# A change to a kernel

A Trainium2 kernel in raw Bass. Each change is traced through the code before it is run; then its result is given, and at the end why.

## The inputs

From the reference program:

~~~python
D_MODEL = 1024
BATCH = 1
SEQ = 2048
DEPTH = 1
DEC_BATCH = 8
DEC_SEQ = 16
PAST_LEN = 4096
CHUNK = 64
POOL_WINDOWS = (2, 4, 8, 16)
POOL_PAST = max(POOL_WINDOWS) - 1
POOL_WIDTH = D_MODEL // 4
POOL_GROUP = POOL_WIDTH // len(POOL_WINDOWS)
CONV_WIDTH = 3 * D_MODEL // 8
CONV_K = 31
SCONV_WIDTH = D_MODEL - POOL_WIDTH - CONV_WIDTH
SCONV_K = 3
MIX_WIDTH = POOL_WIDTH + CONV_WIDTH + SCONV_WIDTH
IN_WIDTH = POOL_WIDTH + 2 * CONV_WIDTH + 3 * SCONV_WIDTH
D_FF = -(-8 * D_MODEL // (3 * 256)) * 256
EPS = 1e-6
kernel_name = 'hybrid_pool_conv_streaming_step'
_drawn_inputs = setup_inputs
def setup_inputs(seed: int = 0) -> dict:
    key = jax.random.key(seed)
    ks = jax.random.split(key, 25)
    f32 = jnp.float32
    def nrm(k, shape, s):
        return jax.random.normal(k, shape, f32) * s
    D = D_MODEL
    return {
        'x_prompt': nrm(ks[0], (BATCH, SEQ, D), 1.0),
        'x_sample': nrm(ks[1], (DEC_BATCH, DEC_SEQ, D), 1.0),
        'c_prompt': nrm(ks[2], (BATCH, D), 1.0),
        'c_sample': nrm(ks[3], (DEC_BATCH, D), 1.0),
        'state_pool': nrm(ks[4], (DEPTH, DEC_BATCH, POOL_PAST, POOL_WIDTH), 1.0),
        'state_conv': nrm(ks[5], (DEPTH, DEC_BATCH, CONV_K - 1, CONV_WIDTH), 0.5),
        'state_sconv': nrm(ks[6], (DEPTH, DEC_BATCH, SCONV_K - 1, SCONV_WIDTH), 1.0),
        'w_ada': nrm(ks[7], (DEPTH, D, 6 * D), 0.5 * D ** -0.5),
        'b_ada': nrm(ks[8], (DEPTH, 6 * D), 0.02),
        'g_pre_mix': 1.0 + nrm(ks[9], (DEPTH, D), 0.05),
        'g_post_mix': 1.0 + nrm(ks[10], (DEPTH, D), 0.05),
        'g_pre_ffn': 1.0 + nrm(ks[11], (DEPTH, D), 0.05),
        'g_post_ffn': 1.0 + nrm(ks[12], (DEPTH, D), 0.05),
        'w_in': nrm(ks[13], (DEPTH, D, IN_WIDTH), D ** -0.5),
        'w_pool': nrm(ks[14], (DEPTH, len(POOL_WINDOWS), POOL_GROUP, POOL_GROUP), POOL_GROUP ** -0.5),
        's_pool': 1.0 + nrm(ks[15], (DEPTH, POOL_WIDTH), 0.05),
        'w_dw': nrm(ks[16], (DEPTH, CONV_K, CONV_WIDTH), CONV_K ** -0.5),
        'b_dw': nrm(ks[17], (DEPTH, CONV_WIDTH), 0.02),
        'ln_g': 1.0 + nrm(ks[18], (DEPTH, CONV_WIDTH), 0.05),
        'ln_b': nrm(ks[19], (DEPTH, CONV_WIDTH), 0.02),
        'w_sc': nrm(ks[20], (DEPTH, SCONV_K, SCONV_WIDTH), SCONV_K ** -0.5),
        'w_out': nrm(ks[21], (DEPTH, MIX_WIDTH, D), MIX_WIDTH ** -0.5),
        'w_gate': nrm(ks[22], (DEPTH, D, D_FF), D ** -0.5),
        'w_up': nrm(ks[23], (DEPTH, D, D_FF), D ** -0.5),
        'w_down': nrm(ks[24], (DEPTH, D_FF, D), D_FF ** -0.5),
    }
def setup_inputs(seed=0):
    import zlib
    import numpy as np
    out = dict(_drawn_inputs(seed))
    spreads = {}
    factors = {'g_post_mix': 3.474,
     'g_pre_ffn': 2.9,
     'g_post_ffn': 4.042,
     's_pool': 7.748,
     'b_dw': 8.0,
     'ln_g': 7.315,
     'ln_b': 37.401}
    for name, (base, spread) in spreads.items():
        noise = np.random.default_rng([zlib.crc32(name.encode()), seed]).standard_normal(out[name].shape)
        drawn = base * np.exp(spread * noise) if base else spread * noise
        out[name] = __import__('jax').numpy.asarray(drawn.astype(out[name].dtype))
    for name, factor in factors.items():
        out[name] = (out[name] * factor).astype(out[name].dtype)
    return out
~~~

## The kernel

This version passes the check below. Parts that the changes do not touch are left out, as marked.

~~~python
from contextlib import ExitStack
import concourse.bass as bass
from concourse import mybir
F32 = mybir.dt.float32
F32R = mybir.dt.float32r
BF16 = mybir.dt.bfloat16
ALU = mybir.AluOpType
ACT = mybir.ActivationFunctionType
P = 128
D = 1024
KD = D // P
T_SAMPLE, T_PROMPT = 128, 2048
SEQS, STEPS = 8, 16
TILES = (T_SAMPLE + T_PROMPT) // P
TB = 4
NT = [2, 3, 4, 4, 4]
NB = len(NT)
T0 = [sum(NT[:b]) for b in range(NB)]
assert sum(NT) == TILES
N = TB * P
RUNS = NT[0] * P // STEPS
EPS = 1e-6
ALIGN, OPERAND = 64, 1024
ROWS = 1 + SEQS
C_PAD, STRIPS = 32, 4
BIAS = C_PAD * (STRIPS - 1) + ROWS
MOD_K = BIAS + 1
WINDOWS = (2, 4, 8, 16)
PAST = max(WINDOWS) - 1
NPOOL, NCONV, NSC = 2, 3, 3
TAPS, STAPS = 31, 3
HIST, SHIST = TAPS - 1, STAPS - 1
NMIX = NPOOL + NCONV + NSC
FF = 2816
WSUM = N + 16
NF = FF // P
PAIRS = NF // 2
HALF = N // 2
KH = KD // 2
PRODUCTS = [("A11", "11", "A"), ("S2", "T2", "B"), ("S1", "T1", "C"), ("S3", "T3", "B"),
            ("A12", "21", "A"), ("S4", "22", "C"), ("A22", "T4", "B")]
NPROD = len(PRODUCTS)
QUARTERS = ["A11", "A12", "A21", "A22"]
SUMS = ["S2", "S4", "S3", "S1"]
# ... lines 45 to 56 stand in the diff
ORDER = [("a", 0), ("g", 0), ("a", 1), ("g", 1), ("a", 2), ("g", 2), ("h", 0), ("c", 0), ("b", 0),
         ("h", 1), ("c", 1), ("b", 1), ("h", 2), ("c", 2), ("b", 2), ("x", 0), ("x", 1)]
NIN = len(ORDER)
SLOT = {"a": 0, "g": 3, "h": 6, "c": 9, "b": 12}
COL0 = {"x": 0, "a": 256, "g": 640, "h": 1024, "b": 1408, "c": 1792}
Y = [("h", 0), ("g", 0), ("g", 1), ("h", 1), ("h", 2), ("a", 0), ("a", 1), ("a", 2)]
Y_ROW = {"g": 0, "a": NPOOL, "h": NPOOL + NCONV}
HIGH = {("h", 0): ("c", 0), ("h", 1): ("c", 1), ("h", 2): ("c", 2),
        ("a", 0): ("b", 1), ("a", 1): ("b", 2), ("a", 2): ("b", 0)}
NY1 = NPOOL + NSC
RING = 5
G_RING = 3
G_LAND = 4
LEAD = 3
EARLY = 6
PRE = 2 * KD
GROUPS = PRE // STRIPS
PART_READ = {part: GROUPS + 1 + n for n, part in enumerate((3, 4, 2, 5))}
PART_ROW = (0, 1, 2, 0, 1, 0)
FOURS = [6, 7, 8, 9, 4, 5, 10, 11]
FOUR_IN = {4: 0, 9: 1, 14: 2}
FOUR_BETWEEN = {1: 3, 6: 4}
FOUR_EARLY = {0: 5, 1: 6, 2: 7}
STREAM = [("in", 0, j_) for j_ in range(NIN)]
STREAM += [("in", 1, j_) for j_ in range(EARLY)]
for c_ in range(NB):
    STREAM += [("out", c_, k_) for k_ in range(NMIX)]
    if c_ + 1 < NB:
        STREAM += [("in", c_ + 1, j_) for j_ in range(0 if c_ else EARLY, NIN)]
    if c_:
        STREAM += [("dn", c_ - 1, k_) for k_ in range(NF)]
    if sliced(c_):
        STREAM += [("sg", c_, p_, i_) for p_ in range(PAIRS) for i_ in range(NPROD)]
    else:
        STREAM += [("gu", c_, m_, i_) for m_ in range(NF) for i_ in range(2)]
STREAM += [("dn", NB - 1, k_) for k_ in range(NF)]
TOTAL = len(STREAM)
PARTS0, PARTS1 = 4, RING
H_SLOTS = 14
PRE_PLACE, PRE_END = [H_SLOTS, 8, H_SLOTS + 4, H_SLOTS + 8], H_SLOTS + 12
def group_under(n):
    return max(g + 1 for g in range(GROUPS) if PRE_PLACE[g] <= H_SLOTS + n < PRE_PLACE[g] + STRIPS)
WARM = (10, 2, 1)
def whole(n):
    return n < PARTS0 or PARTS1 <= n < NIN
def splits(n):
    return sum(not whole(i) for i in range(n + 1))
UNIT = {key: n for n, key in enumerate(STREAM)}
# ... lines 105 to 118 left out
NORMS = [("M", 0), ("M", 1), ("F", 0)]
RES = [("mix", 0)]
for c_ in range(1, NB):
    if c_ + 1 < NB:
        NORMS.append(("M", c_ + 1))
    NORMS.append(("F", c_))
    RES += [("mix", c_), ("ffn", c_ - 1)]
RES.append(("ffn", NB - 1))
CHUNKS_AFTER = {0: [0, 1], 1: [2], 2: [3], 3: [4], 4: [5], 5: [6], 6: [7]}
STATS_AT = [14, 14, 6, 6]
VAR_BEHIND = [4, 4, 2, 2]
ROW_AT = [17, 16, 8]
IN_FIRST, IN_BETWEEN, IN_EARLY, IN_OUT = 7, 1, 10, 2
IN_PROJ = [None, (6, 4), (3, 5), (3, 5), (3, 5)]
IN_DOWN = [None, 1, 2, 3]
IN_GATE_UP = [6, 4, 1, 1]
HEAD = 8
F_AFTER = {12: (0, 1), 13: (2, 3), 14: (4, 5), 15: (6, 7)}
ADA_PAIR = (0, 1, 0, 0, 1, 1)
C_ID, C_EPS, C_NHALF = 0, P, P + TB
C_END = C_NHALF + TB
E_ONES, E_CNT = 0, P
E_FOLD = E_CNT + NPOOL * PAST
E_END = E_FOLD + ROWS
Q_G1, Q_G2, Q_SP, Q_WDW, Q_BDW, Q_LG, Q_LB, Q_WSC = 0, 8, 16, 18, 18 + 93, 114, 117, 120
Q_END = Q_WSC + 9
class Steps:
    def __init__(self, sem):
        self.sem, self.n = sem, 0
    def step(self, instruction):
        instruction.then_inc(self.sem, 1)
        self.n += 1
        return self.n
def norm(kind, b):
    return NORMS.index((kind, b))
def tiles_before_norm(q):
    return sum(NT[b] for _, b in NORMS[:q])
def by_channel(q):
    return NORMS[q][0] == "M" and NORMS[q][1] >= 2
def loads_before_norm(q):
    return sum(NT[b] for kind, b in NORMS[:q] if kind == "M" and b < 2)
def turned(q):
    return NORMS[q][0] == "F" and NORMS[q][1] >= 1
def normalised(q):
# ... lines 163 to 171 stand in the diff
MOD_AT = ({0: (0, 1), 1: (2, 3), 2: (4, 5), 3: (6, 7)}, {12: (0, 1, 2), 13: (3, 4, 5), 14: (6, 7)})
HIGH_AT = ({4: ("11",), 5: ("21",), 6: ("22",), 9: ("T1",), 10: ("T3",), 11: ("T2",), 13: ("T4",)},
           {14: ("11",), 15: ("21", "22"), 17: ("T1",), 18: ("T3",), 19: ("T2",), 20: ("T4",)})
LOW_AT = ({5: ("11", "+T1"), 6: ("21", "+T3"), 7: ("22", "+T2"), 8: ("+T4",), 10: ("T1",), 11: ("T3",), 12: ("T2",), 14: ("T4",)},
          {15: ("11", "+T1"), 16: ("21", "+T3", "22", "+T2"), 17: ("+T4",), 18: ("T1",), 19: ("T3",), 20: ("T2",), 21: ("T4",)})
TERMS = {"T1": ("12", "11"), "T3": ("22", "12"), "T2": ("22", "T1"), "T4": ("21", "T2")}
SUM_ORDER = ["T1", "T3", "T2", "T4"]
def by_combos(q):
    return NORMS[q][0] == "F" and sliced(NORMS[q][1])
def combos_before(q):
    return sum(by_combos(i) for i in range(q))
def h_before(q):
    return KD * sum(not by_combos(i) for i in range(q))
def pair_at(b, p):
    return PAIRS * sum(sliced(i) for i in range(b)) + p
def g_store(b, i):
    slot, n = 0, 0
    slots = 2 if sliced(b) else G_LAND
    for b_ in range(b + 1):
        for i_ in range(PAIRS if sliced(b_) else NF):
            if (b_, i_) > (b, i):
                break
            n += i_ % (2 if sliced(b_) else G_LAND) == i % slots
    return i % slots, 16 * n
def turns(q):
    return sum(turned(i) for i in range(q))
def turned_tiles(q):
    return sum(NT[NORMS[i][1]] for i in range(q) if turned(i))
def tiles_before_res(r):
    return sum(NT[b] for _, b in RES[:r])
def tile_order(r):
    kind, b = RES[r]
    return {2: [0, 1], 3: [1, 0, 2] if kind == "ffn" else [0, 1, 2], 4: [0, 3, 1, 2] if kind == "ffn" else [0, 1, 2, 3]}[NT[b]]
BY_TILE = [r for r in range(len(RES)) if sliced(RES[r][1])]
def tile_ends(r, i):
    return (TB - 1) * BY_TILE.index(r) + i + 1
def res_tile(r, t):
    return tiles_before_res(r) + tile_order(r).index(t) + 1
def res_all(r):
    return tiles_before_res(r + 1)
def evac_count(b, j):
    return NIN * b + j + 1
# ... lines 214 to 217 left out
def build(nc, x_all, x_cols, c_all, consts, consts_a, cols, gpost, b_ada, w_ada, w_mix, w_pool, w_gu, w_dn,
# ... lines 219 to 221 left out
    with ctx:
# ... lines 223 to 390 left out
        sums_stored = sem("sums_stored")
# ... lines 392 to 468 left out
        def in_bank(b, j):
            if b == 1 and j == NIN - 1:
# ... lines 471 to 481 left out
            if by_channel(q):
                return x_chunk(k)
            return h_f[:, k % 2, :]
        def turned_chunk(q, k):
            return xt[:, 0:NT[NORMS[q][1]], k * P:(k + 1) * P]
        def by_tile(ap):
            return ap.rearrange("p (t m) -> p t m", m=P)
        def x_chunk(k):
            return xt[:, :, :].rearrange("p t d -> p (t d)").rearrange("p (k n) -> p k n", k=KD)[:, k, :]
        def norm_row(b):
            return ps[:, stat_bank(b - 1, 2), 0:N]
        def gu_bank(m, i):
            return (6 if m % 2 else 0) + i
        block = ctx.enter_context(nc.Block())
        @block.sync
        def _(sp):
            def source(n):
                key = STREAM[n]
                if key[0] == "in":
                    return w_mix[key[2]]
                if key[0] == "out" and Y[key[2]][0] == "g":
                    return w_fold[Y[key[2]][1]]
                if key[0] == "out":
                    return w_mix[NIN + key[2]]
                if key[0] == "gu":
                    return w_gu[2 * key[2] + key[3]]
                if key[0] == "sg":
                    part = PRODUCTS[key[3]][0]
                    return w_sums[key[2], SUMS.index(part)] if part in SUMS else w_quarter[key[2], QUARTERS.index(part)]
                return w_dn[key[2]]
            def load(*key):
                n = UNIT[key]
                if n >= RING:
                    sp.wait_ge(w_used, last_in_slot(n) + 1 if n != WIDER + RING else n - RING + 1)
                    if n == WIDER + RING:
                        sp.wait_ge(z_ready, NCONV * 2)
                        sp.wait_ge(states_stored, 48)
                else:
                    sp.wait_ge(pre_used, group_under(n))
                if key[0] == "out" and key[1] == 0 and Y[key[2]][0] == "g":
                    p = Y[key[2]][1]
# ... lines 523 to 530 stand in the diff
            def load_quarters(p):
                if p:
                    sp.wait_ge(sums_stored, 16 * p)
                else:
                    sp.wait_ge(h_lo_ready, h_before(norm("F", 0)))
                    sp.wait_ge(fold_stored[0], 16)
                    sp.wait_ge(fold_stored[1], 16)
                sp.dma_start(s_stage[:, :, :], w_quarter[p].rearrange("q p d -> p q d")).then_inc(quarters_landed, 16)
            def load_g(b, k):
                at, w = NF * b + k, NT[b] * P
                if k == 0:
                    for i in range(2 if sliced(b) else G_LAND):
                        n = (PAIRS if sliced(b) else NF) - 1 - i
                        if b < NB - 1:
                            sp.wait_ge(g_stored[g_store(b, n)[0]], g_store(b, n)[1])
                    if b != NB - 2:
                        sp.wait_ge(turn_landed, 16 * STRIPS * STRIPS * turns(norm("F", min(b + 1, NB - 1)) + 1))
                if b == NB - 1 and k % 2 == 0:
                    sp.wait_ge(g_stored[g_store(b, k // 2)[0]], g_store(b, k // 2)[1])
                if at >= G_LAND:
                    sp.wait_ge(g_lo_ready, at - G_LAND + 1)
                sp.dma_start(down_rings(b)[0][:, at % G_LAND, 0:w], g_mem[b % 2, k, :, 0:w]).then_inc(gf_landed[at % G_LAND], 16)
            def load_x(b):
                for t in range(NT[b]):
                    sp.dma_start(xt[:, t, :], x_v[:, T0[b] + t, :]).then_inc(x_landed, 16)
            def load_res(src, b):
                for t in range(NT[b]):
                    sp.dma_start(xr[:, t, :], src[:, T0[b] + t, :]).then_inc(res_landed, 16)
            def store(dst, kind, b):
                sp.wait_ge(res_tiles, res_all(RES.index((kind, b))))
                sp.dma_start(dst[:, T0[b]:T0[b] + NT[b], :], xr[:, 0:NT[b], :]).then_inc(stored, 16)
            def wait_stored(kind, b):
                sp.wait_ge(stored, 16 * (RES.index((kind, b)) + 1))
            sp.dma_start(c_sb[:, :, :], c_all).then_inc(c_landed, 16)
            load_x(0)
            sp.dma_start(con[:, :], consts).then_inc(ident_landed, 16)
            sp.dma_start(col[:, :], cols).then_inc(const_landed, 16)
            for i in range(STRIPS):
                sp.dma_start(pre[:, PRE_PLACE[i // STRIPS] + i % STRIPS, :], w_ada[i]).then_inc(pre_landed[0], 16)
            sp.dma_start(mod[BIAS:MOD_K, :, :], b_ada[:, 0:3]).then_inc(bias_landed[0], 16)
            sp.dma_start(con_a[:, :], consts_a).then_inc(const_landed, 16)
            for i in range(STRIPS, PRE):
                if i == PRE - STRIPS:
                    for j in range(PARTS0):
                        load("in", 0, j)
                sp.dma_start(pre[:, PRE_PLACE[i // STRIPS] + i % STRIPS, :], w_ada[i]).then_inc(pre_landed[i // STRIPS], 16)
            def load_four(f):
                if f >= 2:
                    sp.wait_ge(four_used, f - 1)
                for i in range(STRIPS):
                    sp.dma_start(four_place(f, i), w_ada[STRIPS * FOURS[f] + i]).then_inc(four_landed[f], 16)
            for j in range(PARTS0, NIN):
# ... lines 583 to 601 left out
                if j == 13:
                    for p in range(NPOOL):
                        sp.dma_start(fold[:, p, :], w_mix[NIN + Y.index(("g", p))]).then_inc(fold_landed, 16)
# ... lines 605 to 618 left out
            def turn_back(b, pieces):
                q, n = norm("F", b), NT[b]
                if 0 in pieces:
                    sp.wait_ge(turn_full, turned_tiles(q + 1))
                for i in pieces:
                    a, s = divmod(i, STRIPS)
                    src = strips(turn_of(b)[:, 0:n, :].rearrange("p t (k m) -> p (t k) m", k=KD), a)[:, :, C_PAD * s:C_PAD * (s + 1)]
                    dst = strips(xt[:, 0:n, :].rearrange("p t (k m) -> p (t k) m", k=KD), s)[:, :, C_PAD * a:C_PAD * (a + 1)]
                    sp.dma_start(dst, src).then_inc(turn_landed, 16)
# ... lines 628 to 631 left out
                sp.wait_ge(gates_stored, 16 * (i + 1))
                sp.dma_start((gate1, gate2)[i][:, :], gates[i, 0:1, :].to_broadcast([P, D])).then_inc(gate_landed[i], 16)
                for q in range(SEQS):
                    sp.dma_start((gate1_first, gate2_first)[i][q * STEPS:(q + 1) * STEPS, :],
                                 gates[i, q + 1:q + 2, :].to_broadcast([STEPS, D])).then_inc(gate_landed[i], 16)
            def store_states(last):
                b = NB - 1 if last else 0
                sp.wait_ge(z_ready, NCONV * (b + 1))
                sp.wait_ge(pooled_ready, NPOOL * (b + 1))
                sp.wait_ge(yc_ready, NSC * (b + 1))
                n = NT[b] * P
                for src, dst in (((xa[:, :, n:n + PAST], o_pool_p), (u[:, :, n:n + HIST], o_conv_p),
                                  (su[:, :, n:n + SHIST], o_sconv_p)) if last else
                                 ((xa_s[:, :, :, :], o_pool_s), (u_s[:, :, 0:SEQS, :], o_conv_s),
                                  (su_s[:, :, 0:SEQS, :], o_sconv_s))):
                    sp.dma_start(dst, src).then_inc(states_stored, 16)
            for c in range(NB):
                for k in range(NMIX):
                    load("out", c, k)
                    if c == 0 and k == 1:
                        sp.wait_ge(four_used, len(FOURS))
                        for i, dst in enumerate((gate1, gate2)):
                            sp.dma_start(dst[0:ROWS, :], gpost[i:i + 1, :].to_broadcast([ROWS, D])).then_inc(gpost_landed, 16)
                        load_res(x_v, 0)
                    if c == 0 and k == NMIX - 2:
                        store_gate(0)
                if c + 1 < NB:
                    for j in range(0 if c else EARLY, NIN):
                        load("in", c + 1, j)
                        if c == 0 and j == EARLY:
                            load_gate(0)
                        if c == 0 and j == NIN - 3:
                            store_gate(1)
                        if c == 0 and j == NIN - 1:
                            load_gate(1)
                        if c == 0 and j == EARLY + 2:
                            store_states(False)
                        if j == 12:
                            store(x1_v, "mix", c)
                        if j == 15 and c:
                            wait_stored("mix", c)
# ... lines 673 to 679 stand in the diff
                        load_g(c - 1, k)
                        if c == NB - 1 and k == 11:
                            store(x1_v, "mix", c)
                        if c == NB - 1 and k == 14:
                            wait_stored("mix", c)
# ... lines 685 to 691 stand in the diff
                            load("sg", c, m, i)
                    else:
                        load("gu", c, m, 0)
                        load("gu", c, m, 1)
                    if m == (2 if sliced(c) else 4) and c + 2 < NB:
                        if by_combos(norm("F", c)):
                            sp.wait_ge(c_lo_ready, NPROD * (combos_before(norm("F", c)) + 1))
                        elif turned(norm("F", c)):
                            sp.wait_ge(h_lo_ready, h_before(norm("F", c) + 1))
                        else:
                            sp.wait_ge(t_full, KD * transposed(norm("F", c) + 1))
                            sp.wait_ge(states_stored, 16 * 3)
                        if c:
                            sp.wait_ge(res_tiles, res_all(RES.index(("ffn", c - 1))))
                        sp.dma_start(xt[:, :, :].rearrange("p t d -> p (t d)"), x_cols[c]).then_inc(cols_landed, 16)
                    if m == (3 if sliced(c) else 7) and c:
                        store(y_v, "ffn", c - 1)
                    if m == (4 if sliced(c) else 9):
                        if c:
                            wait_stored("ffn", c - 1)
                        else:
                            wait_stored("mix", 0)
                            sp.wait_ge(xn_ready, normalised(norm("F", 0) + 1))
                        if c + 2 < NB:
                            for t in range(NT[c + 2]):
                                sp.dma_start(xr[:, t, :], x_v[:, T0[c + 2] + t, :]).then_inc(sq_landed, 16)
                        else:
                            load_res(*((x_v, c + 1) if c + 1 < NB else (x1_v, c)))
                    if m == (8 if sliced(c) else 17) and c + 2 < NB:
                        sp.wait_ge(x_ssq, tiles_before_norm(norm("M", c + 2) + 1))
                        load_res(x_v, c + 1)
                    if m == (8 if sliced(c) else 15) and c == NB - 2:
                        store_states(True)
            for k in range(NF):
                load("dn", NB - 1, k)
                load_g(NB - 1, k)
            r = RES.index(("ffn", NB - 1))
            for t in tile_order(r)[:-1]:
                sp.wait_ge(res_tiles, res_tile(r, t))
                sp.dma_start(y_v[:, T0[NB - 1] + t, :], xr[:, t, :]).then_inc(stored, 16)
# ... lines 732 to 739 left out
        def _(pe):
# ... lines 741 to 744 left out
            def ada_group(g):
                if g >= 2:
                    pe.wait_ge(ada_read, g - 1)
                pe.wait_ge(pre_landed[g], 16 * STRIPS)
                for k in range(KD):
                    strip = C_PAD * (k % STRIPS)
                    out = ps[strip:strip + C_PAD, ada_bank(g), :].rearrange("p (a n) -> p a n", a=STRIPS)
                    last = nc.tensor.matmul(out, c_s[:, k, :], pre[:, PRE_PLACE[g]:PRE_PLACE[g] + STRIPS, k * P:(k + 1) * P],
                                            start=k < STRIPS, stop=k >= STRIPS, tile_position=(0, strip),
                                            skip_group_check=True)
                last.then_inc(pre_used, 1)
            def ada_units(f):
                q = FOURS[f]
                g, k0 = STRIPS * q // KD, STRIPS * q % KD
# ... lines 759 to 762 left out
                pe.wait_ge(four_landed[f], 16 * STRIPS)
                for h in range(2):
                    for i in range(STRIPS):
                        strip = C_PAD * i
                        last = nc.tensor.matmul(ps[strip:strip + C_PAD, 2 + 2 * ADA_PAIR[g] + h, :], c_s[:, k0 + i, :],
                                                four_place(f, i)[:, 512 * h:512 * h + 512], start=k0 == 0,
                                                stop=k0 + STRIPS == KD, tile_position=(0, strip), skip_group_check=True)
# ... lines 770 to 845 left out
            def project(b, j):
# ... lines 847 to 861 left out
                by_columns(n, ps[:, in_bank(b, j), 0:w], q, w, j == (PARTS0 if b == 0 else 0), b == 1 and j == NIN - 1)
            def by_rows(r, tiles, units, before=None):
                for t in tiles:
                    for n, high, low, first, end, parts, count in units:
                        c, bank = slice(t * P, (t + 1) * P), sum_bank(r, t)
                        if first and before is not None:
# ... lines 868 to 871 left out
                        for st, mv, one, two in ((high, high_of(n), first, False), (high, low_of(n), False, False),
# ... lines 873 to 880 left out
            def mix_out(c, k):
                n, r = UNIT["out", c, k], RES.index(("mix", c))
                def before(t):
# ... lines 884 to 888 left out
                    elif sliced(c - 1):
                        last = pair_at(c - 1, PAIRS - 1) + 1
# ... lines 891 to 910 left out
            def down(b, ks):
                r, units = RES.index(("ffn", b)), []
                rings = down_rings(b)
                for k in ks:
                    at = NF * b + k
                    units.append((UNIT["dn", b, k], rings[1][:, at % G_RING, :], rings[2][:, at % G_RING, :], k == 0, k == NF - 1,
                                  g_lo_ready, at + 1))
                def before(t):
                    bank = sum_bank(r, t)
                    if b == NB - 1:
                        last = pair_at(b, PAIRS - 1) + 1
# ... lines 922 to 930 left out
                    else:
                        pe.wait_ge(mix_read, res_all(r - 1))
                        if bank == 0:
                            pe.wait_ge(evac_done, evac_count(b + 2, NIN - 1))
# ... lines 935 to 938 left out
            def product(b, p, i):
                n, at = UNIT["sg", b, p, i], pair_at(b, p)
                combo_at, f = COMBOS.index(PRODUCTS[i][1]), norm("F", b)
                for g in range(2):
                    if p == 0 and i < 3 and g == 0:
# ... lines 944 to 948 left out
                        if not sliced(b - 1) and bank == 0:
                            pe.wait_ge(evac_done, evac_count(b + 1, NIN - 1))
# ... lines 951 to 975 left out
            def gate_up(b, m):
                q, w = norm("F", b), NT[b] * P
                for i in range(2):
                    n = UNIT["gu", b, m, i]
                    if m >= 2:
                        pe.wait_ge(g_ready if i else silu_ready, ff_count(b, m - 2))
                    elif m == 0 and b == 0:
                        pe.wait_ge(evac_done, evac_count(1, NIN - 2))
                    elif m == 0 and b + 1 < NB:
                        pe.wait_ge(evac_done, evac_count(b + 1, NIN - 2 + i))
# ... lines 986 to 1045 left out
            for j in range(PARTS0, NIN):
# ... lines 1047 to 1052 left out
            pe.wait_ge(evac_done, evac_count(0, NIN - 1))
# ... lines 1054 to 1072 left out
            for c in range(NB):
                for k in range(NMIX):
                    mix_out(c, k)
                if c + 1 < NB:
                    for j in range(0 if c else EARLY, NIN):
# ... lines 1078 to 1081 left out
                        if c == 0:
                            for ch in F_AFTER.get(j, ()):
# ... lines 1084 to 1087 left out
                for m in range(PAIRS if sliced(c) else NF):
# ... lines 1089 to 1105 left out
        def _(act):
# ... lines 1107 to 1110 left out
            def ahead(*key):
                n = UNIT[key] + LEAD
# ... lines 1113 to 1142 left out
            def mix_squares(kind, b):
# ... lines 1144 to 1146 left out
                for i, t in enumerate(tile_order(r)):
                    if r in BY_TILE and i < NT[b] - 1:
                        act.wait_ge(tile_done, tile_ends(r, i))
                    else:
                        act.wait_ge(w_used, UNIT[("out", b, NMIX - 1) if kind == "mix" else ("dn", b, NF - 1)] + 1)
# ... lines 1152 to 1155 left out
            def modulate(q, k):
# ... lines 1157 to 1165 left out
                elif turned(q):
                    act.wait_ge(turn_landed, 16 * STRIPS * STRIPS * turns(q + 1))
# ... lines 1168 to 1181 left out
            def h_split(q, k):
                w = NT[NORMS[q][1]] * P
                act.wait_ge(t_read, KD * q + k + 1)
                if by_channel(q) and k == 0:
                    b = NORMS[q][1]
                    act.wait_ge(w_used, UNIT[("sg", b - 2, PAIRS - 1, NPROD - 1) if sliced(b - 2) else ("gu", b - 2, NF - 1, 1)] + 1)
                if q == norm("F", 0):
                    act.wait_ge(*((h_free, k + 1) if k < KD - 1 else (w_used, UNIT["in", 1, NIN - 1] + 1)))
                if turned(q):
                    b = NORMS[q][1]
                    act.wait_ge(w_used, UNIT["in", b + 1, NIN - 1] + 1)
# ... lines 1193 to 1263 left out
            def hidden_high(b, k):
# ... lines 1265 to 1267 left out
                if at >= G_RING:
                    b0, k0 = divmod(at - G_RING, NF)
                    act.wait_ge(w_used, UNIT["dn", b0, k0] + 1)
                nc.scalar.activation(g_hi[:, at % G_RING, 0:w], gf[:, at % G_LAND, 0:w], ACT.Copy).then_inc(g_hi_ready, 1)
            def store_sums(key):
                if key in SUMS_KEPT_AT:
                    p = SUMS_KEPT_AT[key]
                    act.wait_ge(sums_made, p + 1)
                    nc.scalar.dma_start(w_sums[p].rearrange("q p d -> p q d"), s_stage[:, :, :]).then_inc(sums_stored, 16)
# ... lines 1277 to 1285 left out
            def combo_high(q, name):
                b, first = NORMS[q][1], NPROD * combos_before(q)
                if name == "11":
                    act.wait_ge(t_read, KD * (q + 1))
                    act.wait_ge(w_used, UNIT[("in", b + 1, NIN - 1) if b + 1 < NB else ("sg", b - 1, PAIRS - 1, NPROD - 1)] + 1)
                    if b == SUMMED + 1:
                        act.wait_ge(sums_stored, 16 * PAIRS)
# ... lines 1293 to 1295 left out
            def first_copies(b, p):
                n, at = UNIT["sg", b, p, 0], pair_at(b, p)
# ... lines 1298 to 1351 left out
            for j in range(NIN):
# ... lines 1353 to 1375 left out
                    ada_out(FOURS[5] // 2)
            spread_ones()
            ada_out(FOURS[7] // 2)
            mean_out(0)
            for i in range(NY1):
                y_split(0, i)
            centred_squares(0)
            ahead("in", 1, 3)
            evacuate(1, 3)
            var_out(0)
            ahead("in", 1, 4)
            evacuate(1, 4)
            conformer_out(0)
            ahead("in", 1, 5)
            evacuate(1, 5)
            for c in range(NB):
                for k in range(NMIX):
                    ahead("out", c, k)
                    store_sums(("out", c, k))
                    if k == 0 and c:
                        if sliced(c - 1):
                            store_pair(c - 1, PAIRS - 1)
                        else:
                            store_chunk(c - 1, NF - 1)
                    if 0 < c < NB - 1:
                        for ch in CHUNKS_AFTER.get(k, []):
                            modulate(norm("M", c + 1), ch)
                            h_split(norm("M", c + 1), ch)
                    elif c and k >= NMIX - G_RING:
                        hidden_high(c - 1, k - (NMIX - G_RING))
                if c + 1 < NB:
                    j0 = 0 if c else EARLY
                    for j in range(j0, NIN):
                        if j == j0:
                            mix_squares("mix", c)
                        ahead("in", c + 1, j)
                        store_sums(("in", c + 1, j))
                        if c == 0 and j == NIN - 1:
                            for ch in range(KD):
                                h_split(norm("F", 0), ch)
                        evacuate(c + 1, j)
# ... lines 1417 to 1426 stand in the diff
                            hidden_high(c - 1, j - (NIN - 2))
                if c:
                    if c + 1 == NB:
                        mix_squares("mix", c)
                    for k in range(NF):
                        ahead("dn", c - 1, k)
                        store_sums(("dn", c - 1, k))
                        if k + 2 < NF and (k or c < NB - 1):
                            hidden_high(c - 1, k + 2)
                        if c + 1 == NB and k == 4:
                            for i, t in enumerate(tile_order(RES.index(("mix", c)))):
                                x_square(norm("F", c), t, i)
                        if c + 1 == NB and k == 6:
                            for t in range(NT[c]):
                                x_normalise(norm("F", c), t)
                        if sliced(c):
                            for ch in MOD_AT[c == NB - 1].get(k, ()):
                                modulate(norm("F", c), ch)
                            for name in HIGH_AT[c == NB - 1].get(k, ()):
                                combo_high(norm("F", c), name)
                        else:
                            for ch in f_chunks(c, k):
                                modulate(norm("F", c), ch)
                                h_split(norm("F", c), ch)
                if c:
                    mix_squares("ffn", c - 1)
                for m in range(PAIRS if sliced(c) else NF):
                    for i in range(NPROD if sliced(c) else 0):
                        ahead("sg", c, m, i)
                        if i == 0:
                            if m:
                                silu_21(c, m - 1)
                            first_copies(c, m)
                        elif i == 2 and m:
                            store_pair(c, m - 1)
                        elif i == 4:
                            silu_22(c, m)
                            silu_11(c, m)
                        elif i == 6:
                            silu_12(c, m)
                        if c + 1 < NB:
# ... lines 1468 to 1483 left out
                    if sliced(c):
                        if m == PAIRS - 1:
                            silu_21(c, m)
                    else:
                        for i in range(2):
                            ahead("gu", c, m, i)
                        if m == STATS_AT[c] + VAR_BEHIND[c] - 1:
                            sum_split(c + 1, 3)
                        act.wait_ge(w_used, UNIT["gu", c, m, 0] + 1)
# ... lines 1493 to 1501 left out
                        store_sums(("gu", c, m))
# ... lines 1503 to 1521 left out
            store_pair(NB - 1, PAIRS - 1)
            for k in range(NF):
                if k + LEAD < NF:
                    ahead("dn", NB - 1, k)
# ... lines 1526 to 1578 left out
        def _(dve):
# ... lines 1580 to 1597 left out
            def ahead(*key):
                n = UNIT[key] + LEAD
# ... lines 1600 to 1632 left out
            def turn_tile(b, t):
                q = norm("F", b)
                dve.wait_ge(xn_ready, normalised(q + 1))
                if t == 0 and b < NB - 1:
                    for i in range(2 if sliced(b - 1) else G_LAND):
                        slot, n = g_store(b - 1, (PAIRS if sliced(b - 1) else NF) - 1 - i)
# ... lines 1639 to 1641 left out
                if t == 0:
                    dve.wait_ge(turn_landed, 16 * STRIPS * STRIPS * turns(q))
# ... lines 1644 to 1673 left out
            def add_first(out, b, p, i, g, done):
                at = pair_at(b, p)
                dve.wait_ge(r1_ready, 2 * at + 1 + g)
                dve.wait_ge(*((w_used, UNIT["sg", b, p, i] + 1) if g else (gate_full, NPROD * at + i + 1)))
                tt(out, chain(i, g), r1[:, at % 2, g, :], ALU.add).then_inc(done, 1)
            def behind_product(b, p, i):
# ... lines 1680 to 1690 left out
                elif i == 4:
# ... lines 1692 to 1697 left out
                    dve.wait_ge(w_used, UNIT["sg", b, p, i] + 1)
                    tt(g_quad(p, 0, 0), chain(4, 1), s11[:, :], ALU.mult).then_inc(g11_ready, 1)
                elif i == 5:
                    for g in range(2):
                        dve.wait_ge(u2_ready, 2 * at + g + 1)
                        dve.wait_ge(*((w_used, UNIT["sg", b, p, i] + 1) if g else (gate_full, NPROD * at + i + 1)))
# ... lines 1704 to 1753 left out
            def mixing(b):
                first = b == 0
                c0 = P if first else 0
# ... lines 1757 to 1763 left out
                def runs(ap):
                    return ap.rearrange("p (s t) -> p s t", t=STEPS) if first else ap
                def tokens(kind, j):
                    return runs(pslot(kind, j)[:, 0:w])
                def conv_in(j, k):
                    return u_s[:, j, :, k:k + STEPS] if first else u[:, j, k:k + w]
                def short_in(j, k):
                    return su_s[:, j, :, k:k + STEPS] if first else su[:, j, k:k + w]
                def keep_history(buf, j, n_hist, src=None):
                    own.step(nc.vector.tensor_copy(buf[:, j, 0:n_hist], buf[:, j, np_:np_ + n_hist] if src is None else src))
                def glu(j):
# ... lines 1775 to 1777 left out
                    if first:
# ... lines 1779 to 1786 left out
                def tap(j, k, at):
                    z = src = raw_in("a", j)
                    if first:
# ... lines 1790 to 1805 left out
                def short_conv(j):
# ... lines 1807 to 1810 left out
                    if first:
# ... lines 1812 to 1826 left out
                    if b < NB - 1:
                        keep_history(su, j, SHIST, su_s[:, j, RUNS - 1, STEPS:] if first else None)
# ... lines 1829 to 1845 left out
                def pooling(c):
# ... lines 1847 to 1851 left out
                    if first:
# ... lines 1853 to 1867 left out
                    if first:
# ... lines 1869 to 1914 left out
                if b < NB - 1:
                    dve.wait_ge(z_ready, NCONV * (b + 1))
                    if first:
                        dve.wait_ge(four_used, len(FOURS) - 1)
                    for j in range(NCONV):
                        keep_history(u, j, HIST, u_s[:, j, RUNS - 1, STEPS:] if first else None)
# ... lines 1921 to 1932 left out
            def sum_z(b):
                dve.wait_ge(z_ready, NCONV * (b + 1))
                dve.wait_ge(evac_done, evac_count(b, NIN - 1))
# ... lines 1936 to 1986 left out
            for j in range(NIN):
# ... lines 1988 to 1997 left out
                advance(mixer, IN_EARLY)
            finish(mixer)
            ahead("in", 1, 2)
            centre(0)
            y_rest(0, 0, NY1)
            ahead("in", 1, 3)
            mixer = mixing(1)
            advance(mixer, 5)
            normalise(0)
            ahead("in", 1, 4)
            dve.wait_ge(gpost_landed, 32)
            gate(0)
            advance(mixer, 3)
            y_rest(0, NY1, NMIX)
            ahead("in", 1, 5)
            for c in range(NB):
                for k in range(NMIX):
                    ahead("out", c, k)
                    if ("out", c, k) in SUMS_AT:
                        weight_sums(SUMS_AT["out", c, k])
                    if c == 0:
                        advance(mixer, IN_OUT)
                    if 0 < c < NB - 1:
                        for ch in CHUNKS_AFTER.get(k, []):
                            h_rest(norm("M", c + 1), ch)
                    elif c and k >= NMIX - G_RING:
                        hidden_low(c - 1, k - (NMIX - G_RING))
                if c:
                    mixer = mixing(c + 1) if c + 1 < NB else None
                if c + 1 < NB:
                    j0 = 0 if c else EARLY
                    for j in range(j0, NIN):
                        if j == j0 and sliced(c):
                            for i in range(NT[c]):
                                weigh("mix", c, i)
                        ahead("in", c + 1, j)
                        if ("in", c + 1, j) in SUMS_AT:
                            weight_sums(SUMS_AT["in", c + 1, j])
                        if j == j0 + 1 and sliced(c):
                            for i in range(NT[c]):
# ... lines 2038 to 2045 stand in the diff
                        if c == 0:
                            for ch in F_AFTER.get(j, ()):
                                modulate_samples(norm("F", 0), ch)
                        if c == 0 and j == NIN - 1:
                            for ch in range(KD):
                                h_rest(norm("F", 0), ch)
                        first, count = IN_PROJ[c + 1]
                        if j >= first and j != j0 + 1:
                            advance(mixer, count)
                        if c and j >= NIN - 2:
                            hidden_low(c - 1, j - (NIN - 2))
                if c:
                    if c + 1 == NB:
                        for i in range(NT[c]):
                            weigh("mix", c, i)
                    for k in range(NF):
                        ahead("dn", c - 1, k)
                        if ("dn", c - 1, k) in SUMS_AT:
                            weight_sums(SUMS_AT["dn", c - 1, k])
                        if k + 2 < NF and (k or c < NB - 1):
                            hidden_low(c - 1, k + 2)
                        if c + 1 == NB and k < NT[c]:
                            join("mix", c, k)
                        if c + 1 == NB and k == 7:
                            for t in range(NT[c]):
                                turn_tile(c, t)
                        if sliced(c):
                            for name in LOW_AT[c == NB - 1].get(k, ()):
                                combo_low(norm("F", c), name)
                        else:
                            for ch in f_chunks(c, k):
                                h_rest(norm("F", c), ch)
                        if c + 1 < NB:
                            advance(mixer, IN_DOWN[c])
                if c and sliced(c):
                    for i in range(NT[c - 1]):
                        weigh("ffn", c - 1, i)
                elif c:
                    residual("ffn", c - 1)
                for m in range(PAIRS if sliced(c) else NF):
                    for i in range(NPROD if sliced(c) else 0):
                        ahead("sg", c, m, i)
# ... lines 2088 to 2114 left out
                    if sliced(c):
                        if m == PAIRS - 1:
                            last_quad(c, m)
                        continue
                    for i in range(2):
                        ahead("gu", c, m, i)
# ... lines 2121 to 2148 left out
                    dve.wait_ge(w_used, UNIT["gu", c, m, 1] + 1)
                    tt(g_out[:, m % G_LAND, 0:w], ps[:, gu_bank(m, 1), 0:w], s_buf[:, m % 2, 0:w], ALU.mult).then_inc(g_ready, 1)
                    if ("gu", c, m) in SUMS_AT:
                        weight_sums(SUMS_AT["gu", c, m])
            hidden_low(NB - 1, 0)
            hidden_low(NB - 1, 1)
            for k in range(NF):
                if k + LEAD < NF:
                    ahead("dn", NB - 1, k)
# ... lines 2158 to 2162 left out
def kernel(x_prompt, x_sample, c_prompt, c_sample, state_pool, state_conv, state_sconv,
# ... lines 2164 to 2183 left out
    for i in range(STRIPS):
# ... lines 2185 to 2203 left out
    pairs = w_gu.reshape(PAIRS, 2, 2, P, 2, KH * P)
    w_quarter = np.stack([pairs[:, r, :, :, h].transpose(0, 2, 1, 3).reshape(PAIRS, P, D)
# ... lines 2206 to 2228 left out
    aps.append(nc.dram_tensor("w_sums", (PAIRS, len(SUMS), P, D), F32, kind="Internal").ap())
# ... lines 2230 to 2239 left out
~~~

## The check

Each version is built for the chip and then run in the instruction-level simulator with its race detector on. The run must end, and the outputs must be finite and agree with the reference within bounds. A version can fail by a data race, a semaphore race, a deadlock, NaN or inf, wrong values, a read of memory that it has not written, or a refusal by the build. The simulator fills memory that was never written with NaN and refuses most reads of bytes that still belong to an earlier tile. The race detector takes semaphore waits and drains, with what follows from them, as order. Queue order serves between TensorE's matmuls and transposes, except in the row-tile case below; on another engine it does not order a compute instruction's write after an earlier compute instruction's read, whatever the distance. It also counts as data races, when nothing orders them, two engines on one PSUM bank and 32-partition quadrant, reads included; two matmuls from different row tiles of one tiling mode into one bank and quadrant; and two Pool instructions in which different Q7 cores both read or both write the same 16 partitions, the cores being counted from each operand's start partition. A wait on an engine's compute instruction covers its earlier compute instructions. Most reads of SBUF or PSUM bytes last written under another tensor's name are refused, padding included.

## Change 1, to the kernel above

~~~diff
--- before.py
+++ after.py
@@ -45,12 +45,15 @@
 COMBOS = ["11", "21", "22", "T1", "T3", "T2", "T4"]
 PLACE = {"11": (0, 0), "12": (0, 2), "21": (KH, 0), "22": (KH, 2), "T1": (0, 0), "T3": (0, 2), "T2": (KH, 2), "T4": (KH, 0)}
 CHAIN_BANK = {"A": 0, "C": 2, "B": 4}
-QUARTERS_AT = {("gu", 0, 10): 0, ("gu", 0, 21): 1, ("in", 2, 3): 2, ("in", 2, 11): 3, ("dn", 0, 3): 4, ("dn", 0, 17): 5,
-               ("gu", 1, 3): 6, ("gu", 1, 8): 7, ("gu", 1, 12): 8, ("gu", 1, 16): 9, ("gu", 1, 20): 10}
-SUMS_AT = {("gu", 0, 16): 0, ("out", 1, 2): 1, ("in", 2, 2): 2, ("in", 2, 11): 3, ("dn", 0, 6): 4, ("dn", 0, 18): 5,
-           ("gu", 1, 3): 6, ("gu", 1, 7): 7, ("gu", 1, 11): 8, ("gu", 1, 15): 9, ("gu", 1, 19): 10}
-SUMS_KEPT_AT = {("gu", 0, 17): 0, ("out", 1, 3): 1, ("in", 2, 3): 2, ("in", 2, 12): 3, ("dn", 0, 8): 4, ("dn", 0, 20): 5,
-                ("gu", 1, 4): 6, ("gu", 1, 8): 7, ("gu", 1, 12): 8, ("gu", 1, 16): 9, ("gu", 1, 20): 10}
+QUARTERS_AT = {("dn", 0, 10): 0, ("gu", 1, 2): 1, ("gu", 1, 6): 2, ("gu", 1, 10): 3, ("gu", 1, 14): 4, ("gu", 1, 18): 5,
+               ("out", 2, 1): 6,
+               ("in", 3, 1): 7, ("in", 3, 5): 8, ("in", 3, 9): 9, ("in", 3, 13): 10}
+SUMS_AT = {("dn", 0, 12): 0, ("gu", 1, 2): 1, ("gu", 1, 6): 2, ("gu", 1, 10): 3, ("gu", 1, 14): 4, ("gu", 1, 18): 5,
+           ("out", 2, 3): 6,
+           ("in", 3, 2): 7, ("in", 3, 6): 8, ("in", 3, 10): 9, ("in", 3, 14): 10}
+SUMS_KEPT_AT = {("dn", 0, 14): 0, ("gu", 1, 3): 1, ("gu", 1, 7): 2, ("gu", 1, 11): 3, ("gu", 1, 15): 4, ("gu", 1, 19): 5,
+                ("out", 2, 5): 6,
+                ("in", 3, 3): 7, ("in", 3, 7): 8, ("in", 3, 11): 9, ("in", 3, 15): 10}
 def sliced(b):
     return NT[b] == TB
 SUMMED = 1
@@ -163,9 +166,7 @@
     return sum(not by_channel(i) for i in range(q))
 def transposed(q):
     return sum(not by_channel(i) and not turned(i) for i in range(q))
-def turn_pieces(c, k):
-    first = 4 * (k - (11 if c == NB - 1 else NIN - 4))
-    return [i for i in range(first, first + 4) if 0 <= i < STRIPS * STRIPS]
+TURN_AT = {11: (0, 1, 2), 12: (3, 4, 5), 13: (6, 7, 8), 14: (9, 10, 11), 15: (12, 13), 16: (14, 15)}
 def f_chunks(c, k):
     at = (k - 6) // 2 if k % 2 == 0 else -1
     return [at] if 0 <= at < KD else []
@@ -523,8 +524,8 @@
                     sp.wait_ge(fold_made, p + 1)
                     sp.dma_start(w_fold[p], fold[:, p, :]).then_inc(fold_stored[p], 16)
                     sp.wait_ge(fold_stored[p], 16)
-                if key == ("sg", SUMMED + 1, 0, 0):
-                    sp.wait_ge(sums_stored, 16 * PAIRS)
+                if key[0:2] == ("sg", SUMMED + 1) and key[3] == 0:
+                    sp.wait_ge(sums_stored, 16 * (key[2] + 1))
                 if key[0:3] in QUARTERS_AT and key[3:] in ((), (0,)):
                     load_quarters(QUARTERS_AT[key[0:3]])
                 sp.dma_start(raw_of(n), source(n)).then_inc(w_landed[slot(n)], 16)
@@ -673,7 +674,7 @@
                             sp.wait_ge(xn_ready, normalised(norm("F", c) + 1))
                             load_res(x1_v, c - 1)
                         if c:
-                            turn_back(c, turn_pieces(c, j))
+                            turn_back(c, TURN_AT.get(j, ()))
                 if c:
                     for k in range(NF):
                         load("dn", c - 1, k)
@@ -685,7 +686,7 @@
                             sp.wait_ge(xn_ready, normalised(norm("F", c) + 1))
                             load_res(x1_v, c - 1)
                         if c == NB - 1:
-                            turn_back(c, turn_pieces(c, k))
+                            turn_back(c, TURN_AT.get(k, ()))
                 for m in range(PAIRS if sliced(c) else NF):
                     if sliced(c):
                         for i in range(NPROD):
@@ -1417,10 +1418,10 @@
                         if c == 0:
                             for ch in F_AFTER.get(j, ()):
                                 modulate(norm("F", 0), ch)
-                        if j == j0 + 3:
+                        if j == j0 + (1 if sliced(c) else 3):
                             for t in range(NT[c]):
                                 x_square(norm("F", c), t)
-                        if j == j0 + 5:
+                        if j == j0 + (3 if sliced(c) else 5):
                             for t in range(NT[c]):
                                 x_normalise(norm("F", c), t)
                         if c and j >= NIN - 2:
@@ -2038,8 +2039,9 @@
                                 join("mix", c, i)
                         elif j == j0 + 1:
                             residual("mix", c)
-                        if c and j in (j0 + 7, j0 + 8):
-                            for t in range(2 * (j - j0 - 7), min(NT[c], 2 * (j - j0 - 7) + 2)):
+                        first = j0 + (5 if sliced(c) else 7)
+                        if c and j in (first, first + 1):
+                            for t in range(2 * (j - first), min(NT[c], 2 * (j - first) + 2)):
                                 turn_tile(c, t)
                         if c == 0 and j == j0 + 2:
                             gate(1)
~~~

### Trace

1. The hunks, in order.
- Hunk 1 moves the schedule of the eleven weight-sum jobs. `QUARTERS_AT` (SP load into `s_stage`), `SUMS_AT` (VectorE work) and `SUMS_KEPT_AT` (ScalarE store to `w_sums`) move from gu 0 .. gu 1 to dn 0 .. in 3. Semaphores touched: `quarters_landed`, `sums_made`, `sums_stored`.
- Hunk 2 replaces `turn_pieces` with the table `TURN_AT` (SP DMAs into `xt`, semaphore `turn_landed`).
- Hunk 3 has `load` of `("sg", 2, p, 0)` wait for `sums_stored` 16*(p+1), where formerly one wait asked for 16*11.
- Hunks 4 and 5 read pieces from `TURN_AT` by j and by k.
- Hunk 6 has ScalarE run `x_square` and `x_normalise` two units earlier for sliced c.
- Hunk 7 has VectorE run `turn_tile` two units earlier for sliced c.

2. Stream order around the moved jobs. `STREAM` gives: out 1 (8 units), in 2 (17), dn 0 (22), gu 1 (44, two per m), out 2 (8), in 3 (17), dn 1 (22), sg 2. SP issues loads in exactly that order. `load_quarters(QUARTERS_AT[...])` comes before the unit's own `sp.dma_start(raw_of(n), ...)`, so a blocked `load_quarters` at unit Q holds back the load of Q and of every later unit. For p > 0 it blocks on `sp.wait_ge(sums_stored, 16 * p)`, the completed store of job p-1.

3. The other side of that wait. ScalarE performs the store in program order: `ahead("in", c + 1, j)` and then `store_sums(("in", c + 1, j))`. `ahead` starts with `n = UNIT[key] + LEAD`, LEAD = 3, so it works on the unit three further on. Its remaining lines are left out. The tail loop's `if k + LEAD < NF: ahead("dn", NB - 1, k)` agrees that it handles unit k+3 and needs that unit to exist. Preparing unit n for TensorE reads the raw weights of n, which `w_landed[slot(n)]` announces. The condition for progress is therefore: position of store p-1, plus 3, lies before position of load Q_p.

4. Does the starting version keep that condition? Store 0 at gu 0,17 follows `ahead` of (17,1), index 35+3 = 38 = (19,0), before (21,0). Store 1 at out 1,3 reaches out 1,6, before in 2,3. Store 2 at in 2,3 reaches in 2,6, before in 2,11. Store 3 at in 2,12 reaches in 2,15, before dn 0,3. Store 4 at dn 0,8 reaches dn 0,11, before dn 0,17. Store 5 at dn 0,20 reaches gu 1 index 1, before (3,0). Store 6 at gu 1,4 reaches index 12, before (8,0) at 16, and the later ones are similar. It holds at every job.

5. The new jobs 0 to 6. Store 0 at dn 0,14 reaches dn 0,17, before gu 1,2. Store 1 at gu 1,3 reaches index 7+3 = 10, before (6,0) at 12. Stores 2, 3 and 4 at gu 1,7, 11 and 15 reach 18, 26 and 34, before 20, 28 and 36. Store 5 at gu 1,19 reaches 42, before out 2,1. These close. Job 0's VectorE step at dn 0,12 looks to dn 0,15, and load 0 is issued at dn 0,10, so the quarters are on their way.

6. Job 7: load at in 3,1 waits for store 6, at out 2,5. Out 2 has eight units, so `ahead("out", 2, 5)` reaches position 8 = in 3,0, which SP issues just before in 3,1. Before it, VectorE runs `weight_sums(6)` at out 2,3, looking only to out 2,6. The margin is one unit, and it closes.

7. Job 8: load at in 3,5 waits `sums_stored >= 16*8 = 128`, which needs store 7. `SUMS_KEPT_AT` puts store 7 at in 3,3. ScalarE at j = 3 first runs `ahead("in", 3, 3)`, which handles in 3,6. SP has issued in 3,0 .. in 3,4 and sits inside `load("in", 3, 5)` before its DMA. in 3,5 and in 3,6 are unissued.

8. Could ScalarE reach store 7 some other way? `store_sums` is called with ("in", 3, 3) only at j = 3, behind that `ahead`. Already at j = 2, `ahead("in", 3, 2)` needs in 3,5, itself held by the same wait. So ScalarE stops one trip earlier, at j = 2, with store 7 still ahead in its queue. VectorE likewise runs `ahead("in", 3, 2)` before `weight_sums(7)`, so it too waits at unit in 3,5 and never raises `sums_made` to 8. The cycle is SP (sums_stored 128) -> ScalarE store 7 -> `ahead` of in 3,5 -> `w_landed` of in 3,5 -> SP.

9. Does a wider ring help? `WIDER` changes slots, and so which `w_used` value a load waits for, not the order of issue on SP. Other queues issue no `raw_of` load in the printed lines. The 7-to-8 gap recurs: Q at 5, 9, 13 against stores at 3, 7, 11 (reaches 6, 10, 14). Three later loads break the condition alike.

10. Hunk 3: `key[3] == 0` is A11, a stored quarter. The first sum of pair p, S2 at i = 1, is issued after it, so 16*(p+1) covers w_sums[p]. The stores share one semaphore. The Trainium skill's DMA page warns that two in flight on one semaphore may mix their counts. Here `load_quarters(p)` waits for store p-1 before job p can begin, so only one is in flight. It closes.

11. Hunks 2, 4 and 5: pieces are 3+3+3+3+2+2 = 16, each once, with piece 0 at 11. For c = 1, `turn_tile` runs at j = 7 and 8, whose `ahead` reaches unit 11. SP issues load 11 before `turn_back` waits for `turn_full`. One-unit margin, closed. For c = 4, `turn_tile` at k = 7 looks to dn 10, also earlier.

12. Hunks 6 and 7: for sliced c, `join` is on VectorE at j = 1, `x_square` on ScalarE at j = 1, `x_normalise` at 3, `turn_tile` at 5 and 6. None needs a unit beyond in c+1,9 before piece 0 at 11. The bodies guarding `xt`, and whatever shares bytes with `s_stage`, are left out, so a race from its longer life stays undecided.

13. Weighing: the wait cycle at in 3,5 holds on every schedule, since it comes from fixed queue orders. Its one unseen link is the landed wait within `ahead`, which the LEAD arithmetic requires. A possible overlap of `s_stage` with unseen buffers ranks below it. The forecast is a hang in block 2, with SP at the quarters of job 8 and ScalarE and VectorE waiting for the weights of in 3,5.

Verdict before the run: it deadlocks (chance of passing: 6 in 100).

### Result

The version deadlocked.

~~~text
DeadlockException: Deadlock detected!
simulate(): machine quiescent with 28 timeline(s) still parked — deadlock:
  core 0 I-17329: parked on SemWait { wait: SyncWait { sync_type: semaphore, id: 133, ant_name: Some("w_landed4"), wait_mode: sem_ge_imm, wait_value: Some(560), wait_reg: None }, receive_overhead_ns: 8 }
  core 0 I-19319: parked on SemWait { wait: SyncWait { sync_type: semaphore, id: 186, ant_name: Some("mix_ssq"), wait_mode: sem_ge_imm, wait_value: Some(12), wait_reg: None }, receive_overhead_ns: 35 }
[cut]
~~~

## Trying a fix

Steps 7 to 9 found it: the `w_landed4` wait for 560, slot 4's 35th load, is likely in 3,5's weights; `mix_ssq` 12 likely waits past mix 2's eleven tiles. The quarters of jobs 8, 9 and 10 must follow the preceding store by four units.

~~~diff
--- before.py
+++ after.py
@@ -48,5 +48,5 @@
 QUARTERS_AT = {("dn", 0, 10): 0, ("gu", 1, 2): 1, ("gu", 1, 6): 2, ("gu", 1, 10): 3, ("gu", 1, 14): 4, ("gu", 1, 18): 5,
                ("out", 2, 1): 6,
-               ("in", 3, 1): 7, ("in", 3, 5): 8, ("in", 3, 9): 9, ("in", 3, 13): 10}
+               ("in", 3, 1): 7, ("in", 3, 7): 8, ("in", 3, 11): 9, ("in", 3, 15): 10}
 SUMS_AT = {("dn", 0, 12): 0, ("gu", 1, 2): 1, ("gu", 1, 6): 2, ("gu", 1, 10): 3, ("gu", 1, 14): 4, ("gu", 1, 18): 5,
            ("out", 2, 3): 6,
~~~

Stores at in 3,3, 3,7 and 3,11 look ahead to units 6, 10 and 14, before quarter loads at 7, 11 and 15. The sums at 6, 10 and 14 look to 9, 13 and 17, so their quarters are issued first. The margin is one unit. The remaining risk is hidden: `s_stage` stays live through in 3, and buffers in left-out lines may overlap it or lack a wait. Chance of passing: 73 in 100.

The patched version passed the check.

The passing run confirms that moving three quarters loads frees the queue; the hunks were not tested alone, and the patched version was not run on a chip. The patch cures the fault and keeps every hunk. It gives up lead: loads 8, 9 and 10 now stand one unit behind the positions of their sums. "mix 2's eleven tiles" is wrong: mix 2 has four, and eleven is the `RES` total up to it. That reading, like the one of `w_landed4`, guesses at left-out lines.

## Why change 1 failed

The deciding rule comes from the code: an in-order program waits for a load placed behind its own later store. Before the change, the wider gaps in the three tables kept each store's look-ahead short of the next quarters load; nothing in `load_quarters` enforces that. A chip would hang too (not run): the waits are semaphore waits in fixed programs, and the Trainium skill's hang page names an unsatisfiable set of semaphore waits as a usual cause.

The trace in hindsight. Steps 7 and 8 decided it, comparing store position plus `LEAD` with the next quarters load. Step 9 is false in "Three later loads break the condition alike": its positions 5, 9 and 13 are three in all, so only two come after the first. The other counts hold: stores at 3, 7 and 11 reach 6, 10 and 14.

The landed wait inside `ahead` rested on left-out lines, which step 13 admitted; the parked `w_landed4` supports it. Step 12 is false in the "longer life" of `s_stage`: from the first quarters load to the last store, the span was gu 0,10 to gu 1,20, which is 112 units of `STREAM`, and became dn 0,10 to in 3,15, which is 79, so it ends later but is shorter. The race that step 12 left open did not show in the patched version, which keeps the new span; that closes it for the checker only. The `turn_back` and squares moves stay in the patched version unchanged.

To carry over. When prefetched loads are gated on a later engine's store, check for each job that the store's position plus the engine's look-ahead lies before the gated load in the issue order, and recheck every gap after moving the schedule tables.
